# A change to a kernel

A Trainium2 kernel in raw Bass. Each change is traced through the code before it is run; then its result is given, and at the end why.

## The inputs

From the reference program:

~~~python
D_MODEL = 1024
BATCH = 1
SEQ = 2048
DEPTH = 1
N_MIXERS = 2
N_POOL_LAYERS = (DEPTH + N_MIXERS - 1) // N_MIXERS
N_LRU_LAYERS = DEPTH // N_MIXERS
N_META = 16
POOL_WINDOWS = (2, 4, 8, 16)
N_POOL_GROUPS = len(POOL_WINDOWS)
POOL_GROUP = D_MODEL // N_POOL_GROUPS
LRU_WIDTH = D_MODEL
LRU_HEADS = 4
LRU_HEAD_DIM = LRU_WIDTH // LRU_HEADS
LRU_C = 8.0
CONV_WIDTH = 4
CONV_LEFT = 1
N_DIRS = 2
N_EXPERTS = 16
CAPACITY_FACTOR = 2
D_EXPERT = 2048
RMS_EPS = 1e-6
kernel_name = "hybrid_pool_rglru_ec_moe_encoder"
_drawn_inputs = setup_inputs
def setup_inputs(seed: int = 0) -> dict:
    key = jax.random.key(seed)
    ks = jax.random.split(key, 20)
    f32 = jnp.float32
    nrm = lambda k, s: jax.random.normal(k, s, f32)
    R, H, hd = LRU_WIDTH, LRU_HEADS, LRU_HEAD_DIM
    a8 = jax.random.uniform(ks[12], (N_LRU_LAYERS, N_DIRS, R), f32, 0.9, 0.999)
    s = a8 ** (1.0 / LRU_C)
    lam = jnp.log(s) - jnp.log1p(-s)
    return {
        "x": nrm(ks[0], (BATCH, SEQ, D_MODEL)),
        "meta_tokens": nrm(ks[1], (N_META, D_MODEL)),
        "norm_mix": 1.0 + 0.02 * nrm(ks[2], (DEPTH, D_MODEL)),
        "norm_ffn": 1.0 + 0.02 * nrm(ks[3], (DEPTH, D_MODEL)),
        "norm_final": 1.0 + 0.02 * nrm(ks[4], (D_MODEL,)),
        "pool_w": nrm(ks[5], (N_POOL_LAYERS, N_POOL_GROUPS, POOL_GROUP, POOL_GROUP)) * POOL_GROUP ** -0.5,
        "pool_scale": 1.0 + 0.02 * nrm(ks[6], (N_POOL_LAYERS, D_MODEL)),
        "lru_w_in": nrm(ks[7], (N_LRU_LAYERS, D_MODEL, 2 * R)) * D_MODEL ** -0.5,
        "lru_conv_w": nrm(ks[8], (N_LRU_LAYERS, CONV_WIDTH, R)) * CONV_WIDTH ** -0.5,
        "lru_conv_b": 0.01 * nrm(ks[9], (N_LRU_LAYERS, R)),
        "lru_w_gates": nrm(ks[10], (N_LRU_LAYERS, N_DIRS, 2, H, hd, hd)) * hd ** -0.5,
        "lru_b_gates": 0.01 * nrm(ks[11], (N_LRU_LAYERS, N_DIRS, 2, H, hd)),
        "lru_lambda": lam,
        "lru_w_out": nrm(ks[13], (N_LRU_LAYERS, R, D_MODEL)) * R ** -0.5,
        "router_w": nrm(ks[14], (DEPTH, D_MODEL, N_EXPERTS)) * D_MODEL ** -0.5,
        "moe_w_gate": nrm(ks[15], (DEPTH, N_EXPERTS, D_MODEL, D_EXPERT)) * D_MODEL ** -0.5,
        "moe_w_up": nrm(ks[16], (DEPTH, N_EXPERTS, D_MODEL, D_EXPERT)) * D_MODEL ** -0.5,
        "moe_w_down": nrm(ks[17], (DEPTH, N_EXPERTS, D_EXPERT, D_MODEL)) * D_EXPERT ** -0.5,
    }
def setup_inputs(seed=0):
    import zlib
    import numpy as np
    out = dict(_drawn_inputs(seed))
    spreads = {}
    factors = {'meta_tokens': 6.924,
     'norm_mix': 3.501,
     'norm_ffn': 4.969,
     'norm_final': 2.862,
     'pool_scale': 3.45}
    for name, (base, spread) in spreads.items():
        noise = np.random.default_rng([zlib.crc32(name.encode()), seed]).standard_normal(out[name].shape)
        drawn = base * np.exp(spread * noise) if base else spread * noise
        out[name] = __import__('jax').numpy.asarray(drawn.astype(out[name].dtype))
    for name, factor in factors.items():
        out[name] = (out[name] * factor).astype(out[name].dtype)
    return out
~~~

## The kernel

This version passes the check below. Parts that the changes do not touch are left out, as marked.

~~~python
from contextlib import ExitStack
import numpy as np
import concourse.bass as bass
from concourse import mybir
D = 1024
SEQ = 2048
META = 16
T = SEQ + META
NE = 16
CAP = 2 * T // NE
F = 2048
WINDOWS = (2, 4, 8, 16)
G = len(WINDOWS)
GD = D // G
EPS = 1e-6
P = 128
# ... lines 17 to 20 left out
NT = -(-(T - 2 * HALO) // STEP)
LAST = T - P
NFIN = SEQ // P
NEG_SLOT = -1000.0
QUAD = 32
# ... lines 26 to 29 left out
ROUNDS = 5
HALF_BITS = 3 * ROUNDS
UNITS = (float(1 << HALF_BITS), 1.0)
STEPS = tuple(tuple(unit * DIGIT ** (ROUNDS - 1 - j) for j in range(ROUNDS)) for unit in UNITS)
KEYS_V = 10
COUNT_V = 8 * 112
COUNT_A = T - COUNT_V
LEFT = CAP - 256
TOK_BLOCKS = ((0, 128), (128, 128), (256, LEFT))
SMALL_ROWS = KD * LEFT
# ... lines 40 to 47 left out
    hi = P if c == NT - 1 else P - HALO
    return lo, hi
def constant_columns():
    cols = {}
# ... lines 52 to 58 stand in the diff
def constants():
    cols, n = constant_columns()
    a = np.zeros((P, n), np.float32)
    def put(name, v):
        a[:, cols[name][0]:cols[name][1]] = np.asarray(v, np.float32).reshape(P, -1)
    pool = np.zeros((P, 3, G, P), np.float64)
    for kind, start in enumerate((0, STEP, LAST)):
        for g, win in enumerate(WINDOWS):
            for j in range(P):
                t = start + j
                lo, hi = max(t - win // 2, 0), min(t + win - win // 2, T)
                rows = np.arange(max(lo, start), min(hi, start + P)) - start
                pool[rows, kind, g, j] += 1.0 / (hi - lo)
                pool[j, kind, g, j] -= 1.0
    put("pool", pool)
    put("ident", np.eye(P))
    k = np.arange(P)
    put("tri", -(k[:, None] >= k[None, :]).astype(np.float32))
    put("same_expert", (k[:, None] % NE) == (k[None, :] % NE))
    put("first", k[:, None] == np.arange(NE)[None, :])
    slots = np.append(np.arange(256), 256 + np.arange(SMALL_ROWS) % LEFT)
    put("slots", np.broadcast_to(slots - SLOT0, (P, PICKED)))
    reset = np.ones((P, NE, NT))
    reset[:, :, 0] = 0
    put("reset", reset)
    valid = np.zeros((P, NT))
    tok = np.zeros((P, NT))
    for c in range(NT):
        lo, hi = tile_valid(c)
        valid[lo:hi, c] = 1
        tok[:, c] = tile_start(c) + k
    put("valid", valid)
# ... lines 91 to 96 stand in the diff
    put("far", FAR + k)
    rank = k // NE
    search = np.zeros((P, 2, ROUNDS + 1))
    for half, steps in enumerate(STEPS):
        search[:, half, 0] = rank * steps[0] - UNITS[half] / 2
        for j, step in enumerate(steps):
            below = steps[j + 1] if j + 1 < ROUNDS else 0.0
            search[:, half, j + 1] = rank * (below - step) - step
    put("search", search)
    return a
def encoder_kernel(nc: bass.Bass, x, meta_tokens, norm_mix, norm_ffn, norm_final, pool_w, pool_scale,
                   router_w, moe_w_gate, moe_w_up, moe_w_down, consts, out):
    f32, f32r = mybir.dt.float32, mybir.dt.float32r
    bf16, i32 = mybir.dt.bfloat16, mybir.dt.int32
# ... lines 111 to 113 left out
    ds = bass.ds
    cols, NCONST = constant_columns()
    POOL_COLS = cols["pool"][1]
    h_acc = nc.dram_tensor("h_acc", [T, D], f32, kind="Internal").ap()
    h_halves = h_acc.rearrange("t (m c) -> (t m) c", c=512)
# ... lines 119 to 126 left out
    with ctx:
        def sb(name, shape, dt, where=ctx):
            return where.enter_context(nc.sbuf_tensor(name, shape, dt))
        def sem(name):
            return ctx.enter_context(nc.semaphore(name))
# ... lines 132 to 139 left out
        slot_rows = sb("slot_rows", [P, NE, NT], i32)
        aff_kept = sb("aff_kept", [P, NE, NT], f32)
        slot_now = sb("slot_now", [P, NT], i32)
        pair_now = sb("pair_now", [P, NT, 2], i32)
        listed_rows = sb("listed_rows", [P, 3, 2], i32)
        far = sb("far", [P, 1], f32)
        listed = sb("listed", [P, 3, 5], f32)
        picked = sb("picked", [P, 2, NE, NT], bf16)
        tile_cum = sb("tile_cum", [P, 2, NE, NT], f32)
        need = sb("need", [P, NE], f32)
        rank = sb("rank", [P, 2, NE, NT], f32)
# ... lines 151 to 157 stand in the diff
        ones = sb("ones", [P, P], f32)
        ones_b = sb("ones_b", [P, P], bf16)
        tri_b = sb("tri_b", [P, P], bf16)
        phase12 = ExitStack()
# ... lines 162 to 171 left out
        rw_wide = sb("rw_wide", [P, KD, QUAD], f32, phase1)
# ... lines 173 to 209 left out
        idx = sb("idx", [P, 3], i32)
# ... lines 211 to 213 left out
        idx_now = sb("idx_now", [P, 3], i32)
        gates_now = sb("gates_now", [P, 3], f32)
        idx_small = sb("idx_small", [P, 1], i32)
        idx_chunk = sb("idx_chunk", [P, 1], i32)
# ... lines 218 to 224 left out
        silu = sb("silu", [P, 4, CAP], f32)
        hid = sb("hid", [P, 2, CAP], f32)
        y_rows = sb("y_rows", [P, 2, D], f32)
        x_rows = sb("x_rows", [P, 2, D], f32)
        hid_left = sb("hid_left", [P, KF, LEFT], f32)
# ... lines 230 to 237 stand in the diff
        junk = sb("junk", [P, D], f32)
        y_more = sb("y_more", [P, D], f32)
        y_t = sb("y_t", [P, KD, CAP], f32)
        h_rows = sb("h_rows", [P, 3, D], f32)
        fin_rows = [x_rows[:, 0], x_rows[:, 1], x_more[:]]
        last_rows = [y_rows[:, 0], y_rows[:, 1], y_more[:]]
# ... lines 244 to 249 left out
        meta_far = sb("meta_far", [P, 3], i32)
        idx_out = sb("idx_out", [P, 3], i32)
        bank = ctx.enter_context(nc.psum_tensor("bank", [P, 8, 512], f32))
        def const(name):
            a, b = cols[name]
# ... lines 255 to 263 left out
        def split_view(idx, last=False):
# ... lines 265 to 293 left out
        loaded_c = sem("loaded_c")
# ... lines 295 to 351 left out
        list_ready = sem("list_ready")
        list_kept = sem("list_kept")
# ... lines 354 to 358 left out
        carrier_set = sem("carrier_set")
        gathered = [sem(f"gathered{b}") for b in range(3)]
        x_turned = sem("x_turned")
# ... lines 362 to 368 left out
        y_t_done = sem("y_t_done")
        y_turned = sem("y_turned")
        hid_left_done = sem("hid_left_done")
# ... lines 372 to 385 stand in the diff
        last_setup = sem("last_setup")
        last_placed = sem("last_placed")
        last_added = sem("last_added")
        last_squared = sem("last_squared")
# ... lines 390 to 394 left out
        last_stored = sem("last_stored")
        block = ctx.enter_context(nc.Block())
        SMALL = 8
# ... lines 398 to 409 stand in the diff
            if i < KD // 2:
                return bank[:, at + i, :].rearrange("p (k t) -> p k t", k=2)
            return bank[:, at, 0:SMALL_ROWS].rearrange("p (k t) -> p k t", k=KD)
# ... lines 413 to 421 left out
        def _(sp):
            def load_tile(t, s, rows=None):
                src = x2[ds(STEP * t - META, P), :] if rows is None else rows
                sp.dma_start(h_in[:, s, :], src).then_inc(loaded_h[s], 16)
            sp.dma_start(h_in[0:META, 0, :], meta_tokens).then_inc(loaded_h[0], 16)
            sp.dma_start(h_in[META:P, 0, :], x2[0:P - META, :]).then_inc(loaded_h[0], 16)
            def load_kind(kind, done):
                at = slice(kind * G * P, (kind + 1) * G * P)
                sp.dma_start(cst[:, at], consts[:, at]).then_inc(done, 16)
            load_kind(0, loaded_kind0)
            sp.dma_start(ident[:], consts[:, cols["ident"][0]:cols["ident"][1]]).then_inc(loaded_nmix, 16)
            sp.dma_start(nmix_rows[:], norm_mix[0].rearrange("(k p) -> k p", p=P)).then_inc(loaded_nmix, 16)
            load_tile(1, 1)
            load_kind(1, loaded_kind1)
            sp.dma_start(pscale[:], pool_scale[0].partition_broadcast(P)).then_inc(loaded_pw[0], 16)
            pool_w_v = pool_w[0].rearrange("g (k p) d -> p (g k) d", p=P)
            for i in range(2):
                half = slice(KD // 2 * i, KD // 2 * (i + 1))
                sp.dma_start(pw[:, half], pool_w_v[:, half]).then_inc(loaded_pw[i], 16)
            load_tile(2, 2)
            sp.dma_start(nffn[:], norm_ffn[0].partition_broadcast(P)).then_inc(loaded_c, 16)
            sp.dma_start(rw[:], router_w[0].rearrange("(k p) e -> p k e", p=P)).then_inc(loaded_c, 16)
# ... lines 444 to 450 stand in the diff
            sp.dma_start(cst[:, POOL_COLS:], consts[:, POOL_COLS:]).then_inc(loaded_c, 16)
            sp.dma_start(nfin[:], norm_final.partition_broadcast(P)).then_inc(loaded_c, 16)
            def tile_out(i0, j, load=None):
# ... lines 454 to 460 left out
                sp.wait_ge(mixed, upto(i0, j, 0))
                sp.dma_start(h_acc[ds(row0 + lo, hi - lo), :], h_mid[lo:hi, s, :]).then_inc(stored_h[s], 16)
                if load is not None:
                    load(i0 + 4 + BODY * j, i0 % 4)
                sp.wait_ge(normed, upto(i0, j, 0))
                sp.dma_start(u_rows[ds(row0 + lo, hi - lo), :], u_out[lo:hi, s, :]).then_inc(stored_u[s], 16)
            def load_last_tile(t, s):
                load_tile(t, s, x2[LAST - META:SEQ, :])
# ... lines 469 to 480 left out
            for m in range(4, SLOTS):
                if m == LAST_SLOTS:
                    for s in range(2):
                        sp.wait_ge(stored_h[s], 16 * ((NT + 1 - s) // 2))
                        sp.wait_ge(stored_u[s], 16 * ((NT + 1 - s) // 2))
                    sp.wait_ge(part_routed, NT)
# ... lines 487 to 502 left out
            with sp.Fori(0, NE - 1) as n:
                for m in range(SLOTS, 24):
                    sp.wait_ge(split_lo, QE * n + 2 * (m - SLOTS) + 2)
# ... lines 506 to 509 left out
                for m in range(SLOTS):
                    k = 2 * m + 1
                    if k in SPLIT_LATER:
                        sp.wait_ge(split_lo, QE * n + 32 + k + 1)
                    else:
                        sp.wait_ge(left_done, 32 * n + 2 * k + 2)
                    gate_up_piece(n + 1, m)
            for m in range(SLOTS, 24):
                there = m - SLOTS if m < SLOTS + LAST_SLOTS else m - LAST_SLOTS
                sp.wait_ge(split_lo, QE * (NE - 1) + 2 * there + 2)
# ... lines 520 to 524 left out
        def _(pool):
            nc.gpsimd.memset(carrier[:], 0.0).then_inc(carrier_set, 1)
            pool.wait_ge(carrier_set, 1)
            nc.gpsimd.memset(ones[:], 1.0).then_inc(setup_p, 1)
            nc.gpsimd.memset(ones_b[:], 1.0).then_inc(setup_p, 1)
            nc.gpsimd.memset(rw_wide[:], 0.0).then_inc(rw_widened, 1)
            nc.gpsimd.memset(slot[:], NEG_SLOT).then_inc(setup_p, 1)
            nc.gpsimd.memset(vals[:], 0.0).then_inc(setup_p, 1)
# ... lines 533 to 542 stand in the diff
                nc.gpsimd.tensor_copy(vals[:, 0:NT, k], const(name)).then_inc(vals_done, 1)
            nc.gpsimd.tensor_copy(pair_now[:, :, 0], const("tok")).then_inc(list_copied, 1)
            def carry_wait():
                nc.gpsimd.tensor_tensor(carrier[:, 0:1], carrier[:, 1:2], carrier[:, 1:2], ALU.mult)\
                  .then_inc(carrier_set, 1)
            def gather(first=False):
                for b in range(2):
                    pool.indirect_dma_start(x_rows[:, b, :], None, u_rows,
                                            bass.IndirectOffsetOnAxis(ap=idx[:, b:b + 1], axis=0))\
                        .then_inc(gathered[b], 16)
                if first:
                    pool.wait_ge(list_ready, 3)
                pool.indirect_dma_start(x_left[0:SMALL_ROWS, :], None, u_chunks,
                                        bass.IndirectOffsetOnAxis(ap=idx_chunk[0:SMALL_ROWS, :], axis=0))\
# ... lines 557 to 572 left out
            def send_list(n):
# ... lines 574 to 580 left out
                for c in range(NT):
                    pool.wait_ge(quarters, QE * n + c + 10)
                    pool.wait_ge(carrier_set, CARRIES * n + 1 + c)
                    carry_wait()
# ... lines 585 to 588 left out
                pool.wait_ge(carrier_set, CARRIES * n + 1 + NT)
                carry_wait()
                with nc.allow_non_contiguous_dma(reason="a list of pairs"):
                    pool.dma_start(listed_rows[:, 0:2, :], list_rows[0:256, :].rearrange("(b p) v -> p b v", p=P))\
                        .then_inc(list_read, 16)
                    for t in range(LEFT):
                        pool.dma_start(listed_rows[t:SMALL_ROWS:LEFT, 2, :],
# ... lines 596 to 600 left out
            pool.wait_ge(list_ready, 1)
# ... lines 602 to 604 left out
            with pool.Fori(0, NE - 1) as n:
                send_list(n)
                pool.wait_ge(list_ready, 3 * n + 6)
                pool.wait_ge(carrier_set, CARRIES * n + 2 + NT)
# ... lines 609 to 636 stand in the diff
            pool.wait_ge(last_setup, 3)
            def invert_final(t, s, turns):
                pool.wait_ge(fin_squared, t + 1)
                nc.gpsimd.tensor_tensor(fin[:, s, 1:2], fin[:, s, 0:1], eps_sum[:, 0:1], ALU.add)\
                  .then_inc(fin_raised, 1)
                pool.wait_ge(fin_raised, t + 1)
                pool.wait_ge(fin_scaled, 3 * turns)
# ... lines 644 to 649 left out
            for b, (_, k) in enumerate(TOK_BLOCKS):
                pool.indirect_dma_start(h_rows[0:k, b, :], None, h_acc,
                                        bass.IndirectOffsetOnAxis(ap=idx[0:k, b:b + 1], axis=0))\
                    .then_inc(last_gathered, 16)
            for r in range(3, NFIN // 3):
# ... lines 655 to 659 left out
            nc.gpsimd.tensor_tensor(early_ss[:, 0], part_ss[:, 0], part_ss[:, 1], ALU.add).then_inc(early_summed, 1)
            pool.wait_ge(early_summed, 1)
            nc.gpsimd.tensor_tensor(early_ss[:, 1], early_ss[:, 0], eps_sum[:], ALU.add).then_inc(early_summed, 1)
            pool.wait_ge(early_summed, 2)
            pool.wait_ge(last_squared, 9)
            nc.gpsimd.tensor_tensor(early_ss[:, 2], part_ss[:, 2], early_ss[:, 1], ALU.add).then_inc(early_summed, 1)
            for s in range(3):
                pool.wait_ge(fin_stored[s], 16 * len(range(s, NFIN, 3)))
# ... lines 668 to 675 left out
        def _(act):
            def root(dst, src, done):
                nc.scalar.activation(dst, src, ACT.Sqrt, bias=eps[:, 0:1], scale=1.0 / D).then_inc(done, 1)
# ... lines 679 to 689 left out
            def step(i0, j):
# ... lines 691 to 714 left out
                if here(-2):
# ... lines 716 to 718 left out
                    nc.scalar.activation(u_t[:], two_banks(4), ACT.Copy).then_inc(turned_out, 1)
            square_in(-1, 0, 1)
            step(-1, 0)
            for k in range(0, KD, 4):
                act.wait_ge(weights_scaled, k + 4)
                nc.scalar.activation(pw_hi[:, k:k + 4], pw[:, k:k + 4], ACT.Copy).then_inc(weights_hi, 1)
# ... lines 725 to 735 left out
            nc.scalar.activation(key[:, 0, KEYS_V:NT], many_keys(0, KEYS_V, NT), ACT.Copy).then_inc(keyed_a, 1)
            def key_out(i, b):
                act.wait_ge(key_turned, 5 * i + b + 1)
                for src, dst in key_columns(i, b):
                    nc.scalar.activation(dst, src, ACT.Copy).then_inc(key_out_a, 1)
# ... lines 741 to 744 left out
            for half in range(2):
                if half == 1:
                    act.wait_ge(merged, 2)
                for j in range(ROUNDS):
                    g = ROUNDS * half + j
                    act.wait_ge(cand_done, g + 1 + half)
                    nc.scalar.activation(marks_a[:], key_t[:, half, COUNT_V:], ACT.Sign, bias=cand[:, 0:1],
                                         scale=-1.0, accum_out=signs[:]).then_inc(signed, 1)
                    if half == 0 and j > 0:
                        key_out(1, j - 1)
                if half == 0:
                    key_out(1, ROUNDS - 1)
            for a in range(3):
                act.wait_ge(loaded_w[a // 2], 16)
                nc.scalar.activation(w_hi[:, a], quarter_view(a // 2, a % 2), ACT.Copy).then_inc(split_hi, 1)
            nc.scalar.preload_act_table(ACT.Silu)
            def split_ahead(n, a, last=False):
# ... lines 762 to 764 left out
                act.wait_ge(loaded_w[slot_of(piece, last)], loads_of(n, piece, last))
                act.wait_ge(quarters, QE * n + a - 3)
                nc.scalar.activation(w_hi[:, a % 4], split_view(a, last), ACT.Copy).then_inc(split_hi, 1)
# ... lines 768 to 774 stand in the diff
            def store_final(t, s):
                act.wait_ge(fin_scaled, t + 1)
                nc.scalar.dma_start(out[0, ds(P * t, P), :], fin_rows[s]).then_inc(fin_stored[s], 16)
            def reload_final(t, s, turns):
# ... lines 779 to 791 stand in the diff
            for i in range(XT):
                round_x(i, i + 1, 4)
            def rows_out(n):
                act.wait_ge(scattered, 48 * n)
                act.wait_ge(list_kept, 3 * n + 3)
                act.wait_ge(quarters, QE * n + QE)
                for f in range(4):
                    b_, half = f // 2, f % 2
                    nc.scalar.activation(y_rows[:, b_, half * 512:half * 512 + 512], bank[:, 4 + f, :], ACT.Copy,
                                         scale=gates_now[:, b_:b_ + 1]).then_inc(y_rows_done, 1)
            def gate_up(n, b, with_finals=False, rows_of=None):
                for q in range(8):
                    split_ahead(n, 8 * b + q + 3, with_finals)
                    if q == 0 and rows_of is not None:
                        rows_out(rows_of)
                    fc = 2 * (q // 4) + q % 2
                    if q % 4 < 2:
                        act.wait_ge(quarters, QE * n + 8 * b + q + 1)
                        act.wait_ge(hid_done, KF * n + 4 * b)
                        nc.scalar.activation(silu[:, fc], bank[:, q % 4, 0:CAP], ACT.Silu)\
                          .then_inc(silu_done, 1)
                    else:
                        act.wait_ge(hid_done, KF * n + 4 * b + fc + 1)
                        if not with_finals:
                            nc.scalar.activation(hid_left[:, 4 * b + fc], hid[:, fc % 2, 256:CAP], ACT.Copy)\
                              .then_inc(hid_left_done, 1)
                        nc.scalar.activation(hid_hi[:, 4 * b + fc], hid[:, fc % 2], ACT.Copy).then_inc(hid_hi_done, 1)
                    if with_finals:
                        finals(8 * (b - 1) + q)
            def square_last(f):
                part_, b_ = f // 3, f % 3
                cols_, k = LAST_PARTS[part_][0], TOK_BLOCKS[b_][1]
                act.wait_ge(last_added, f + 1)
                if f > 0:
                    act.wait_ge(last_squared, f)
                nc.scalar.activation(junk[0:k, cols_], last_rows[b_][0:k, cols_], ACT.Square,
                                     accum_out=part_ss[0:k, part_, b_:b_ + 1]).then_inc(last_squared, 1)
            def root_last(b_):
                k = TOK_BLOCKS[b_][1]
                act.wait_ge(early_summed, 3)
                act.wait_ge(last_squared, 10 + b_)
                nc.scalar.activation(last_root[0:k, b_:b_ + 1], part_ss[0:k, 3, b_:b_ + 1], ACT.Sqrt,
                                     bias=early_ss[0:k, 2, b_:b_ + 1]).then_inc(last_rooted, 1)
            def down(n):
                for k in range(KF):
                    split_ahead(n, 32 + k + 3)
                    if 8 <= k < 8 + XT:
                        round_x(k - 8, XT * n + XT + k - 7)
            def last_down(n):
# ... lines 841 to 855 stand in the diff
                    gate_up(n, b)
# ... lines 857 to 867 stand in the diff
            last_down(NE - 1)
            for b in range(3):
                square_last(9 + b)
                root_last(b)
        @block.vector
        def _(dve):
            nc.vector.memset(eps[:], EPS).then_inc(setup_v, 1)
            def make_band(i0, j, a):
                s = (i0 + a) % 4
                kind = 1 if not isinstance(j, int) else {0: 0, NT - 1: 2}.get(i0 + a, 1)
# ... lines 878 to 882 left out
                nc.vector.tensor_scalar(band[:, s % 2, :], const("pool")[:, kind * G * P:(kind + 1) * G * P],
                                        inv1[:, s:s + 1], None, ALU.mult).then_inc(banded, 1)
            def step(i0, j, banded_before=False):
# ... lines 886 to 900 left out
                if here(-1):
# ... lines 902 to 908 left out
                    nc.vector.scalar_tensor_tensor(out=u_out[:, s % 2, :], in0=h_mid[:, s % 2, :],
                                                   scalar=inv2[:, s:s + 1], in1=nffn[:], op0=ALU.mult,
                                                   op1=ALU.mult).then_inc(normed, 1)
                if here(0):
# ... lines 913 to 917 left out
                    nc.vector.tensor_tensor(h_mid[:, s, :], two_banks(2), h_in[:, i0 % 4, :],
                                            ALU.add).then_inc(mixed, 1)
# ... lines 920 to 926 left out
            def scale_weights(i):
                dve.wait_ge(loaded_pw[i], 32 - 16 * i)
                for k in range(4 * i, 4 * i + 4):
                    g = k // 2
                    nc.vector.scalar_tensor_tensor(out=pw[:, k, :], in0=pw[:, k, :], scalar=nmix[:, k:k + 1],
                                                   in1=pscale[:, g * GD:(g + 1) * GD], op0=ALU.mult,
                                                   op1=ALU.mult).then_inc(weights_scaled, 1)
# ... lines 934 to 940 left out
            for i in range(FIRST):
                if i == 1:
                    dve.wait_ge(loaded_c, 16 * SMALL)
# ... lines 944 to 982 left out
            def search(half, j):
                g = ROUNDS * half + j
                dve.wait_ge(cand_done, g + 1 + half)
                nc.vector.tensor_scalar(marks_v[:], key_t[:, half, 0:COUNT_V], cand[:, 0:1], None,
                                        ALU.is_ge, ALU.add, accum_out=count[:]).then_inc(counted, 1)
# ... lines 988 to 998 left out
                nc.vector.scalar_tensor_tensor(out=cand[:], in0=bank[:, 5, 0:1], scalar=STEPS[half][j],
                                               in1=ahead[:], op0=ALU.mult, op1=ALU.add).then_inc(cand_done, 1)
# ... lines 1001 to 1005 left out
            dve.wait_ge(cand_done, ROUNDS + 1)
# ... lines 1007 to 1009 left out
            for span in (slice(COUNT_V, T), slice(0, COUNT_V)):
                nc.vector.scalar_tensor_tensor(out=key_t[:, 1, span], in0=key_t[:, 0, span],
                                               scalar=middle[:, 0:1], in1=key_t[:, 1, span],
                                               op0=ALU.subtract, op1=ALU.add).then_inc(merged, 1)
# ... lines 1014 to 1017 left out
            dve.wait_ge(cand_done, 2 * ROUNDS + 2)
# ... lines 1019 to 1053 left out
            def find_first_slots():
# ... lines 1055 to 1067 left out
                link(nc.vector.scalar_tensor_tensor(out=slot[:, 0:NT], in0=chosen[:, 0], scalar=SLOT_SHIFT,
                                                    in1=place[:, 0], op0=ALU.mult, op1=ALU.add))
# ... lines 1070 to 1076 left out
            def read_first_list():
# ... lines 1078 to 1080 left out
                nc.vector.scalar_tensor_tensor(out=idx[:, 0:2], in0=listed[:, 0:2, 0], scalar=16.0,
                                               in1=listed[:, 0:2, 1], op0=ALU.mult, op1=ALU.add)\
                  .then_inc(list_ready, 1)
                nc.vector.tensor_copy(listed[0:SMALL_ROWS, 2], bank[0:SMALL_ROWS, 4, 0:5]).then_inc(list_v, 1)
                dve.wait_ge(list_v, 2)
                nc.vector.scalar_tensor_tensor(out=idx[:, 2:3], in0=listed[:, 2, 0:1], scalar=16.0,
                                               in1=listed[:, 2, 1:2], op0=ALU.mult, op1=ALU.add)\
# ... lines 1088 to 1094 stand in the diff
            def read_list(m):
                dve.wait_ge(list_kept, 3 * m)
                dve.wait_ge(list_read, 16 * READS * m)
                for landed in gathered:
# ... lines 1099 to 1105 stand in the diff
                    n, a = n + 1, a - 48
                dve.wait_ge(split_hi, QE * n + a + 1)
                if not last and a - 32 in SPLIT_LATER:
                    dve.wait_ge(left_done, 32 * n + 2 * (a - 32) + 2)
                nc.vector.tensor_tensor(w_lo[:, a % 4], split_view(a, last), w_hi[:, a % 4].bitcast(f32),
                                        ALU.subtract).then_inc(split_lo, 1)
            def rest_of_x(i, count_, at=0):
                dve.wait_ge(x_hi_done, count_)
                nc.vector.tensor_tensor(x_part(x_lo, i), turned_x(i, at), x_part(x_hi, i).bitcast(f32),
                                        ALU.subtract).then_inc(x_lo_done, 1)
            def add_left(n, step_):
                j = LEFT_STEPS.get(step_)
                if j is None:
                    return
                k, t = j // LEFT, j % LEFT
# ... lines 1121 to 1124 left out
                if k % 2 == 1 and t == LEFT - 1 and k not in SPLIT_LATER:
# ... lines 1126 to 1147 left out
            def final_tile(t):
                s = t % 3
                dve.wait_ge(fin_inverted, t + 1)
                nc.vector.scalar_tensor_tensor(out=fin_rows[s], in0=fin_rows[s],
                                               scalar=fin[:, s, 2:3],
                                               in1=nfin[:], op0=ALU.mult, op1=ALU.mult).then_inc(fin_scaled, 1)
            def gate_up(n, b, with_finals=False, left_of=None):
                for q in range(8):
                    fc = 2 * (q // 4) + q % 2
                    if q % 4 >= 2:
                        dve.wait_ge(quarters, QE * n + 8 * b + q + 1)
                        dve.wait_ge(silu_done, KF * n + 4 * b + fc + 1)
                        nc.vector.tensor_tensor(hid[:, fc % 2], silu[:, fc], bank[:, q % 4, 0:CAP],
                                                ALU.mult).then_inc(hid_done, 1)
                    split_rest(n, 8 * b + q + 3, with_finals)
                    if q % 4 >= 2:
                        dve.wait_ge(hid_hi_done, KF * n + 4 * b + fc + 1)
                        nc.vector.tensor_tensor(hid_lo[:, 4 * b + fc], hid[:, fc % 2],
                                                hid_hi[:, 4 * b + fc].bitcast(f32), ALU.subtract)\
                          .then_inc(hid_lo_done, 1)
                    if left_of is not None:
# ... lines 1169 to 1176 stand in the diff
                    gate_up(n, b)
                split_rest(n, 35)
                dve.wait_ge(scattered, 48 * n)
                dve.wait_ge(y_rows_done, 4 * n)
# ... lines 1181 to 1188 stand in the diff
                        split_rest(n, 32 + k + 3)
                    add_left(n, 32 + k)
                    if 8 <= k < 8 + XT:
                        rest_of_x(k - 8, XT * n + XT + k - 7)
                gate_up(n + 1, 0, left_of=n)
            n = NE - 1
            dve.wait_ge(list_ready, 3 * NE)
            nc.vector.tensor_scalar(meta_far[:], idx[:], float(META), 4096.0, ALU.is_lt, ALU.mult)\
              .then_inc(last_placed, 1)
            dve.wait_ge(last_placed, 1)
            nc.vector.scalar_tensor_tensor(out=idx_out[:], in0=idx[:], scalar=-float(META), in1=meta_far[:],
                                           op0=ALU.add, op1=ALU.add).then_inc(last_placed, 1)
            nc.vector.tensor_scalar(nfin[:], nfin[:], float(D) ** 0.5, None, ALU.mult).then_inc(last_placed, 1)
            dve.wait_ge(last_placed, 3)
            for b in range(1, 4):
                gate_up(n, b, with_finals=True)
            def add_last(f):
                part_, b_ = f // 3, f % 3
                cols_, k = LAST_PARTS[part_][0], TOK_BLOCKS[b_][1]
                width = cols_.stop - cols_.start
                dve.wait_ge(y_turned, f + 1)
                nc.vector.scalar_tensor_tensor(out=last_rows[b_][0:k, cols_],
                                               in0=bank[0:k, LAST_PARTS[part_][1][b_], 0:width],
                                               scalar=gates[0:k, b_:b_ + 1], in1=h_rows[0:k, b_, cols_],
                                               op0=ALU.mult, op1=ALU.add).then_inc(last_added, 1)
            def weigh_last(f):
                cols_, k = LAST_PARTS[f // 3][0], TOK_BLOCKS[f % 3][1]
                dve.wait_ge(last_added, f + 1)
                nc.vector.tensor_tensor(h_rows[0:k, f % 3, cols_], last_rows[f % 3][0:k, cols_], nfin[0:k, cols_],
                                        ALU.mult).then_inc(last_weighted, 1)
            def scale_last(b_):
                k = TOK_BLOCKS[b_][1]
                dve.wait_ge(last_rooted, b_ + 1)
                nc.vector.reciprocal(last_inv[0:k, b_:b_ + 1], last_root[0:k, b_:b_ + 1]).then_inc(last_inverted, 1)
                dve.wait_ge(last_inverted, b_ + 1)
# ... lines 1224 to 1239 stand in the diff
                for b in range(3):
                    add_last(3 * part_ + b)
                for b in range(3):
                    weigh_last(3 * part_ + b)
# ... lines 1244 to 1246 left out
        def _(pe):
# ... lines 1248 to 1261 left out
            def step(i0, j):
# ... lines 1263 to 1277 left out
                if here(-3):
# ... lines 1279 to 1284 left out
                    for k in range(KD):
                        quad = slice(QUAD * (k % 4), QUAD * (k % 4) + QUAD)
# ... lines 1287 to 1303 left out
                if here(-3):
                    pe.wait_ge(part_out, upto(i0, j, -3))
                    mm(bank[:, 6, ds(NE * (i0 - 3) + (BODY * NE) * j, NE)], partial[:, (i0 - 3) % 2, :],
                       const("fold"), True, True).then_inc(routed, 1)
# ... lines 1308 to 1311 left out
            for i in range(-1, FIRST):
                if i == 2:
                    pe.wait_ge(loaded_c, 16 * SMALL)
# ... lines 1315 to 1341 left out
            mm(bank[:, 5, 0:NE], ones[:], thr_diag[:], True, True).then_inc(thr_spread, 1)
            def prefixes(e0, e1, done, at):
                span = slice(e0 * NT, e1 * NT)
                for k in range(2):
                    pe.wait_ge(picked_done, done + k + 1)
                    src = picked[:, k, e0:e1].rearrange("p e c -> p (e c)")
                    mm(bank[:, at + 2 + k, span], ones_b[:], src, True, True).then_inc(prefixed, 1)
                    mm(bank[:, at + k, span], tri_b[:], src, True, True).then_inc(prefixed, 1)
# ... lines 1350 to 1359 left out
            def turn_pair(i, at=0):
# ... lines 1361 to 1364 left out
                last.then_inc(x_turned, 1)
            def turn_left(m, at=0):
                pe.wait_ge(x_lo_done, XT * m + 1)
                turn_block(bank[:, at, 0:P], x_left[:]).then_inc(x_turned, 1)
# ... lines 1369 to 1380 left out
            for b in range(2):
                pe.wait_ge(gathered[b], 16)
                for k in range(KD):
                    at = k % 2 * 256 + b * P
                    last = turn_block(bank[:, 4 + k // 2, at:at + P], x_rows[:, b, k * P:(k + 1) * P])
                    if b == 1 and k % 2 == 1:
                        last.then_inc(x_turned, 1)
            pe.wait_ge(gathered[2], 16)
            turn_left(0, 4)
            pe.wait_ge(x_lo_done, XT)
# ... lines 1391 to 1397 left out
            def down_row(n, k):
                pe.wait_ge(split_lo, QE * n + 32 + k + 1)
                if k == 0:
                    pe.wait_ge(hid_lo_done, KF * n + KF - 4)
                    pe.wait_ge(y_rows_done, 4 * n)
                    pe.wait_ge(quad_done, n)
# ... lines 1404 to 1437 left out
            def turn_last(part_):
                cols_, banks = LAST_PARTS[part_]
                pe.wait_ge(y_t_done, cols_.stop // P)
                for b, (s0, k) in enumerate(TOK_BLOCKS):
                    if part_ > 1:
                        pe.wait_ge(last_added, 3 * (part_ - 2) + b + 1)
# ... lines 1444 to 1447 left out
            with pe.Fori(0, NE - 1) as n:
# ... lines 1449 to 1461 left out
                pe.wait_ge(x_lo_done, XT * n + 2 * XT)
# ... lines 1463 to 1467 left out
            pe.wait_ge(quad_done, NE - 1)
# ... lines 1469 to 1494 left out
~~~

## The check

Each version is built for the chip and then run in the instruction-level simulator with its race detector on. The run must end, and the outputs must be finite and agree with the reference within bounds. A version can fail by a data race, a semaphore race, a deadlock, NaN or inf, wrong values, a read of memory that it has not written, or a refusal by the build. The simulator fills memory that was never written with NaN and refuses most reads of bytes that still belong to an earlier tile.

## Change 1, to the kernel above

~~~diff
--- before.py
+++ after.py
@@ -52,7 +52,7 @@
     at = 0
     for name, n in (("pool", 3 * G * P), ("ident", P), ("tri", P), ("same_expert", P), ("first", NE),
                     ("slots", PICKED), ("reset", NE * NT), ("valid", NT), ("valid_m1", NT),
-                    ("tok_hi", NT), ("tok_lo", NT), ("chunk", 1), ("fold", NE), ("far", 1), ("tok", NT), ("search", 2 * (ROUNDS + 1))):
+                    ("tok_hi", NT), ("tok_lo", NT), ("chunk", 1), ("quad", 2 * LEFT), ("fold", NE), ("far", 1), ("tok", NT), ("search", 2 * (ROUNDS + 1))):
         cols[name] = (at, at + n)
         at += n
     return cols, at
@@ -91,6 +91,8 @@
     put("valid_m1", valid - 1)
     put("tok_hi", tok // 16)
     put("chunk", k // LEFT)
+    quad = np.arange(2 * LEFT)
+    put("quad", np.where(k[:, None] == quad % LEFT, quad // LEFT, 3 * T))
     put("tok_lo", tok % 16)
     put("fold", (k % QUAD)[:, None] == np.arange(NE)[None, :])
     put("tok", tok)
@@ -151,7 +153,12 @@
         chosen = sb("chosen", [P, NE, NT], f32)
         place = sb("place", [P, NE, NT], f32)
         reset = sb("reset", [P, NE * NT], f32)
-        chunk = sb("chunk", [P, 1], f32)
+        chunk_quad = sb("chunk_quad", [P, 1 + 2 * LEFT], f32)
+        chunk = chunk_quad[:, 0:1]
+        quad = chunk_quad[:, 1:]
+        quad_i = sb("quad_i", [P, 2 * LEFT], i32)
+        idx_quad = sb("idx_quad", [P, 1], i32)
+        gate_quad = sb("gate_quad", [P, 1], f32)
         eps = sb("eps", [P, 1], f32)
         carrier = sb("carrier", [P, 2], f32)
         x_left = sb("x_left", [P, P], f32)
@@ -230,8 +237,6 @@
         all_but_last = ExitStack()
         acc_left = sb("acc_left", [P, LEFT, D], f32, all_but_last)
         y_quad = sb("y_quad", [P, 512], f32, all_but_last)
-        y_four = sb("y_four", [2 * LEFT, 512], f32, all_but_last)
-        y_small = sb("y_small", [2 * LEFT, 512], f32, all_but_last)
         raw_more = sb("raw_more", [P, SLOTS - LAST_SLOTS, 8 * 256], f32, all_but_last)
         all_but_last.close()
         x_more = sb("x_more", [P, D], f32)
@@ -372,14 +377,14 @@
         left_done = sem("left_done")
         folded = sem("folded")
         quad_done = sem("quad_done")
-        quad_packed = sem("quad_packed")
-        small_done = sem("small_done")
+        quad_set = sem("quad_set")
         y_rows_done = sem("y_rows_done")
         scattered = sem("scattered")
         fin_squared = sem("fin_squared")
         fin_raised = sem("fin_raised")
         fin_inverted = sem("fin_inverted")
         fin_scaled = sem("fin_scaled")
+        fin_first = [sem(f"fin_first{s}") for s in range(3)]
         fin_loaded = [sem(f"fin_loaded{s}") for s in range(3)]
         fin_stored = [sem(f"fin_stored{s}") for s in range(3)]
         last_gathered = sem("last_gathered")
@@ -398,12 +403,13 @@
         LIST_BANKS = (6, 7, 4)
         XT = KD // 2 + 1
         READS = 3
+        FIN_STEP = 6
         LAST_PARTS = ((slice(0, 512), (4, 5, 6)), (slice(512, 768), (7, 0, 1)),
                       (slice(768, 896), (4, 5, 6)), (slice(896, D), (7, 0, 1)))
         CARRIES = NT + 5
         LEFT_STEPS = {20: 0, 21: 1, 22: 2, 23: 3, 24: 4, 25: 5, 26: 6, 28: 7, 29: 8, 30: 9,
                       **{32 + i: 10 + i for i in range(16)},
-                      48: 26, 49: 27, 50: 28, 52: 29, 53: 30, 54: 31}
+                      48: 26, 49: 27, 50: 28, 51: 29, 52: 30, 53: 31}
         LEFT_AT = {j: step_ for step_, j in LEFT_STEPS.items()}
         SPLIT_LATER = tuple(k for k in range(1, KF, 2) if 32 + k - 3 > LEFT_AT[2 * k + 1])
         def turned_x(i, at):
@@ -444,7 +450,7 @@
             load_kind(2, loaded_c)
             load_tile(3, 3)
             with nc.allow_non_contiguous_dma(reason="a column"):
-                sp.dma_start(chunk[:], consts[:, cols["chunk"][0]:cols["chunk"][1]]).then_inc(loaded_c, 16)
+                sp.dma_start(chunk_quad[:], consts[:, cols["chunk"][0]:cols["quad"][1]]).then_inc(loaded_c, 16)
             with nc.allow_non_contiguous_dma(reason="a column"):
                 sp.dma_start(far[:], consts[:, cols["far"][0]:cols["far"][1]]).then_inc(loaded_c, 16)
             sp.dma_start(reset[:], consts[:, cols["reset"][0]:cols["reset"][1]]).then_inc(loaded_c, 16)
@@ -533,10 +539,14 @@
             nc.gpsimd.memset(listed[:], 0.0).then_inc(setup_p, 1)
             nc.gpsimd.memset(x_left[:], 0.0).then_inc(setup_p, 1)
             nc.gpsimd.memset(listed_rows[:], 0).then_inc(setup_p, 1)
+            nc.gpsimd.memset(idx_quad[:], 3 * T).then_inc(quad_set, 1)
+            nc.gpsimd.memset(gate_quad[:], 0.0).then_inc(quad_set, 1)
+            pool.wait_ge(quad_set, 2)
             pool.wait_ge(loaded_c, 16 * SMALL)
             pool.wait_ge(rw_widened, 1)
             nc.gpsimd.tensor_copy(rw_wide[:, :, 0:NE], rw[:]).then_inc(rw_widened, 1)
             nc.gpsimd.tensor_copy(tri_b[:], const("tri")).then_inc(setup_p, 1)
+            nc.gpsimd.tensor_copy(quad_i[:], quad).then_inc(quad_set, 1)
             nc.gpsimd.tensor_copy(iota[:], const("slots")).then_inc(setup_p, 1)
             pool.wait_ge(setup_p, 9)
             for k, name in enumerate(("tok_hi", "tok_lo")):
@@ -609,28 +619,36 @@
                 pool.wait_ge(x_turned, XT * n + XT)
                 carry_wait()
                 gather()
+                pool.wait_ge(list_kept, 3 * n + 3)
+                pool.wait_ge(scattered, 48 * n)
+                pool.wait_ge(carrier_set, CARRIES * n + 3 + NT)
+                carry_wait()
+                pool.wait_ge(carrier_set, CARRIES * n + 4 + NT)
+                for j in range(2 * LEFT):
+                    at = slice(QUAD * j, QUAD * j + LEFT)
+                    pool.wait_ge(quad_set, 4 * LEFT * n + 3 + 2 * j)
+                    nc.gpsimd.tensor_tensor(idx_quad[at, :], idx_small[0:LEFT, :], quad_i[0:LEFT, j:j + 1], ALU.add)\
+                      .then_inc(quad_set, 1)
+                    pool.wait_ge(quad_set, 4 * LEFT * n + 4 + 2 * j)
+                    nc.gpsimd.tensor_tensor(gate_quad[at, :], gates_now[0:LEFT, 2:3], ones[0:LEFT, 0:1], ALU.mult)\
+                      .then_inc(quad_set, 1)
+                pool.wait_ge(quad_set, 4 * LEFT * (n + 1) + 3)
                 pool.wait_ge(y_rows_done, 4 * n + 4)
-                pool.wait_ge(list_kept, 3 * n + 3)
-                pool.wait_ge(carrier_set, CARRIES * n + 3 + NT)
-                pool.wait_ge(scattered, 48 * n)
+                pool.wait_ge(carrier_set, CARRIES * n + 4 + NT)
                 carry_wait()
                 for b in range(2):
                     pool.indirect_dma_start(h_acc, bass.IndirectOffsetOnAxis(ap=idx_now[:, b:b + 1], axis=0),
                                             y_rows[:, b, :], None, compute_op=ALU.add).then_inc(scattered, 16)
                 pool.wait_ge(quad_done, n + 1)
-                pool.wait_ge(carrier_set, CARRIES * n + 4 + NT)
-                carry_wait()
-                pool.dma_start(y_four[:], y_quad[0:P:QUAD, :]).then_inc(quad_packed, 16)
-                pool.wait_ge(quad_packed, 16 * n + 16)
-                nc.gpsimd.tensor_tensor(y_small[:], y_four[:],
-                                        gates_now[0:2 * LEFT, 2:3].broadcast_to([2 * LEFT, 512]),
-                                        ALU.mult).then_inc(small_done, 1)
-                pool.wait_ge(small_done, n + 1)
                 pool.wait_ge(carrier_set, CARRIES * n + 5 + NT)
                 carry_wait()
-                pool.indirect_dma_start(h_halves, bass.IndirectOffsetOnAxis(ap=idx_small[0:2 * LEFT, :], axis=0),
-                                        y_small[:], None, compute_op=ALU.add).then_inc(scattered, 16)
+                pool.indirect_dma_start(h_halves, bass.IndirectOffsetOnAxis(ap=idx_quad[:, 0:1], axis=0),
+                                        y_quad[:], None, bounds_check=2 * T - 1, oob_is_err=False,
+                                        compute_op=ALU.add).then_inc(scattered, 16)
             pool.wait_ge(scattered, 48 * (NE - 1))
+            pool.wait_ge(x_turned, XT * NE)
+            for s in range(3):
+                pool.dma_start(fin_rows[s], h_acc[P * s + META:P * s + META + P, :]).then_inc(fin_first[s], 16)
             nc.gpsimd.memset(minus_half[:], -0.5).then_inc(last_setup, 1)
             nc.gpsimd.memset(part_ss[:], 1.0).then_inc(last_setup, 1)
             nc.gpsimd.memset(eps_sum[:], D * EPS).then_inc(last_setup, 1)
@@ -768,7 +786,10 @@
             def load_final(t, s):
                 nc.scalar.dma_start(fin_rows[s], h_acc[ds(P * t + META, P), :]).then_inc(fin_loaded[s], 16)
             def square_final(s, turns):
-                act.wait_ge(fin_loaded[s], 16 * turns + 16)
+                if turns == 0:
+                    act.wait_ge(fin_first[s], 16)
+                else:
+                    act.wait_ge(fin_loaded[s], 16 * turns)
                 act.wait_ge(fin_raised, 3 * turns)
                 nc.scalar.activation(junk[:], fin_rows[s], ACT.Square,
                                      accum_out=fin[:, s, 0:1]).then_inc(fin_squared, 1)
@@ -779,13 +800,15 @@
                 act.wait_ge(fin_stored[s], 16 * turns + 16)
                 load_final(t + 3, s)
             def finals(step_):
-                if step_ % 2 == 0 and step_ // 2 < NFIN:
-                    square_final(step_ // 2 % 3, step_ // 2 // 3)
-                if step_ % 2 == 1 and step_ // 2 < NFIN:
-                    store_final(step_ // 2, step_ // 2 % 3)
-                    before = step_ // 2 - 1
-                    if 0 <= before < NFIN - 3:
-                        reload_final(before, before % 3, before // 3)
+                t = (step_ - FIN_STEP) // 2
+                if step_ % 2 == 0 and 0 <= t < NFIN:
+                    square_final(t % 3, t // 3)
+                if step_ % 2 == 1 and 0 <= t < NFIN - 1:
+                    store_final(t, t % 3)
+                if step_ % 2 == 1 and 0 <= t - 1 < NFIN - 3:
+                    reload_final(t - 1, (t - 1) % 3, (t - 1) // 3)
+                if step_ == FIN_STEP + 2 * NFIN:
+                    store_final(NFIN - 1, (NFIN - 1) % 3)
             def round_x(i, done, at=0):
                 act.wait_ge(x_turned, done)
                 nc.scalar.activation(x_part(x_hi, i), turned_x(i, at), ACT.Copy).then_inc(x_hi_done, 1)
@@ -841,15 +864,19 @@
                 for q in range(16):
                     if q + 3 < 16:
                         split_ahead(n, 32 + q + 3, True)
+                    if q == 14:
+                        finals(24 + q)
                     if q % 4 >= 2:
                         m = 2 * (q // 4) + q % 2
                         act.wait_ge(quarters, QE * n + 32 + q + 1)
                         nc.scalar.activation(y_t[:, m], bank[:, m % 4, 0:CAP], ACT.Copy).then_inc(y_t_done, 1)
-                    finals(24 + q)
-                    if 12 <= q <= 14:
+                    if q != 14:
+                        finals(24 + q)
+                    part_ = {11: 0, 13: 1, 14: 2}.get(q)
+                    if part_ is not None:
                         act.wait_ge(last_setup, 2)
                         for b in range(3):
-                            square_last(3 * (q - 12) + b)
+                            square_last(3 * part_ + b)
             gate_up(0, 0)
             with act.Fori(0, NE - 1) as n:
                 for b in range(1, 4):
@@ -857,11 +884,8 @@
                 down(n)
                 gate_up(n + 1, 0, rows_of=n)
                 act.wait_ge(folded, n + 1)
-                act.wait_ge(quad_packed, 16 * n)
-                nc.scalar.activation(y_quad[:], bank[:, 4, :], ACT.Copy).then_inc(quad_done, 1)
-            act.wait_ge(scattered, 48 * (NE - 1))
-            for s in range(3):
-                load_final(s, s)
+                act.wait_ge(quad_set, 4 * LEFT * (n + 1) + 3)
+                nc.scalar.activation(y_quad[:], bank[:, 4, :], ACT.Copy, scale=gate_quad[:, 0:1]).then_inc(quad_done, 1)
             for b in range(1, 4):
                 gate_up(NE - 1, b, with_finals=True)
             nc.scalar.preload_act_table(ACT.Sqrt)
@@ -1088,7 +1112,7 @@
                   .then_inc(list_v, 1)
                 dve.wait_ge(list_v, 3)
                 nc.vector.scalar_tensor_tensor(out=idx_chunk[:], in0=idx[:, 2:3], scalar=float(KD),
-                                               in1=chunk[:], op0=ALU.mult, op1=ALU.add).then_inc(list_ready, 1)
+                                               in1=chunk, op0=ALU.mult, op1=ALU.add).then_inc(list_ready, 1)
                 nc.vector.tensor_tensor(part[:], listed[:, :, 4], listed[:, :, 3], ALU.add).then_inc(list_v, 1)
                 dve.wait_ge(list_v, 4)
                 nc.vector.tensor_tensor(gates[:], part[:], listed[:, :, 2], ALU.add).then_inc(list_ready, 1)
@@ -1099,7 +1123,7 @@
                     dve.wait_ge(landed, 16 * m)
                 nc.vector.tensor_copy(idx[:], listed_rows[:, :, 0]).then_inc(list_ready, 1)
                 nc.vector.scalar_tensor_tensor(out=idx_chunk[:], in0=listed_rows[:, 2, 0:1], scalar=float(KD),
-                                               in1=chunk[:], op0=ALU.mult, op1=ALU.add).then_inc(list_ready, 1)
+                                               in1=chunk, op0=ALU.mult, op1=ALU.add).then_inc(list_ready, 1)
                 nc.vector.tensor_copy(gates[:], listed_rows[:, :, 1].bitcast(f32)).then_inc(list_ready, 1)
             def split_rest(n, a, last=False):
                 if a >= 48:
@@ -1169,8 +1193,8 @@
                         add_left(left_of, 48 + q)
                     if not with_finals and b > 0:
                         add_left(n, 8 * b + q)
-                    if with_finals and q % 2 == 0:
-                        final_tile(4 * (b - 1) + q // 2)
+                    if with_finals and q % 2 == 0 and 8 * (b - 1) + q >= FIN_STEP:
+                        final_tile((8 * (b - 1) + q - FIN_STEP) // 2)
             gate_up(0, 0)
             with dve.Fori(0, NE - 1) as n:
                 for b in range(1, 4):
@@ -1181,8 +1205,7 @@
                 dve.wait_ge(list_ready, 3 * n + 3)
                 nc.vector.tensor_copy(idx_now[:], idx[:]).then_inc(list_kept, 1)
                 nc.vector.tensor_copy(gates_now[:], gates[:]).then_inc(list_kept, 1)
-                nc.vector.scalar_tensor_tensor(out=idx_small[:], in0=idx[:, 2:3], scalar=2.0, in1=chunk[:],
-                                               op0=ALU.mult, op1=ALU.add).then_inc(list_kept, 1)
+                nc.vector.tensor_scalar(idx_small[:], idx[:, 2:3], 2.0, None, ALU.mult).then_inc(list_kept, 1)
                 read_list(n + 1)
                 for k in range(KF):
                     if k > 0:
@@ -1224,16 +1247,18 @@
                 dve.wait_ge(last_weighted, 10 + b_)
                 nc.vector.tensor_scalar(h_rows[0:k, b_, :], h_rows[0:k, b_, :], last_inv[0:k, b_:b_ + 1], None,
                                         ALU.mult).then_inc(last_scaled, 1)
-            dve.wait_ge(last_gathered, 48)
             for q in range(16):
                 if q + 3 < 16:
                     split_rest(n, 32 + q + 3, True)
-                if q % 2 == 0 and 12 + q // 2 < NFIN:
-                    final_tile(12 + q // 2)
+                if q % 2 == 0 and (24 + q - FIN_STEP) // 2 < NFIN - 1:
+                    final_tile((24 + q - FIN_STEP) // 2)
+                if q == 9:
+                    dve.wait_ge(last_gathered, 48)
                 if 9 <= q < 12:
                     add_last(q - 9)
             for f in range(3, 6):
                 add_last(f)
+            final_tile(NFIN - 1)
             for f in range(6):
                 weigh_last(f)
             for part_ in range(2, 4):
~~~

### Trace

1. Hunks in order.
 - `constant_columns`/`constants`: adds `quad`, 4 columns (LEFT = 258 − 256 = 2).
 - Tensors: `chunk_quad` [P,5] replaces `chunk`; `quad_i`, `idx_quad`, `gate_quad` added; `y_four`, `y_small` removed, so `raw_more` and what overlays it shift.
 - Semaphores: `quad_packed`, `small_done` out; `quad_set`, `fin_first[3]` in.
 - `FIN_STEP = 6`; `LEFT_STEPS` tail becomes 48..53.
 - SP: one load covers chunk and quad.
 - Pool: memsets, `quad_i` copy, building of `idx_quad`/`gate_quad`, scatter straight from `y_quad`, first three final loads.
 - ACT: `square_final`, `finals`, `last_down` reordered; `y_quad` scaled; old final loads removed.
 - DVE: `in1=chunk`, `final_tile` schedule, `idx_small`, `last_gathered` wait, `final_tile(NFIN - 1)`.

2. Constants. `chunk` and `quad` are adjacent, so `consts[:, cols["chunk"][0]:cols["quad"][1]]` is 5 columns, matching `chunk_quad`. There is still one increment on `loaded_c`, so the total behind `16 * SMALL` holds. Pool reads `quad` after that wait. The `quad = slice(...)` in PE's `step` is local to that function.

3. Do the scatter indices name the right rows? Row 32j+r gets `idx_small[r]` plus j//2 if r = j%2, else plus 3T = 6192. Limit is 2T−1 = 4127, so only four rows remain: 0 (token 0, half 0), 33 (token 1, half 0), 64 (token 0, half 1), 97 (token 1, half 1). Other rows keep the memset 6192. The removed lines took rows 0, 32, 64, 96. Rows 33 and 97 are right if the fold gives all 32 rows of a quadrant one sum; the fold matmul is left out, so this stays unproved. The whole-bank copy `bank[:, 4, :]` is consistent with it. The live indices are distinct if the two tokens are, so the Trainium skill's warning on repeated scatter indices does not bite.

4. Operands of the Pool building. Inputs start at partition 0, outputs at 0, 32, 64, 96; all SBUF, int32 + int32 to int32, fp32 × fp32. No PSUM. `ones` precedes the `setup_p` 9 wait. `idx_small` and `gates_now` come with `list_kept` 3n+3, which is waited.

5. `quad_set` counts. Two memsets give 2 and `quad_i` gives 3. At n = 0 the waits are 3,4,5,...,10, then 11 = 8+3. At n = 7 they start at 59 and end at 67; at n = 14 they start at 115 and end at 123. They match. ACT waits the same final value before reading `gate_quad`. Pool's rewrite next trip follows `quad_done` n and `scattered` 48n. ACT's rewrite of `y_quad` follows `scattered` 48n in `rows_out`.

6. Carries. Each trip still has three after `send_list`, at 2+NT, 3+NT (moved up), 4+NT, and 5+NT counting the one before `gather`; the end is CARRIES(n+1)+1. Closed.

7. Does Pool's earlier wait on `list_kept` 3n+3 deadlock? DVE makes it before `read_list(n + 1)`, and Pool has already waited `list_ready` 3n+6, which comes later on DVE. Closed.

8. Final loads. Pool waits `scattered` 720 and `x_turned` 80 (5 × 16), so `x_rows` is free and `acc_left` under `x_more` has been folded. ACT's later reloads follow `fin_stored`, itself behind `fin_first`, so losing ACT's `scattered` wait leaves no gap. `fin_loaded[s]` at 16·turns fits because turn 0 moved to `fin_first`.

9. Overlay. Without 4 KiB, `raw_more` starts at 10 KiB of the scope, so `y_more` (8 to 12 KiB) now overlies its first 2 KiB. `y_more` is written by `add_last` at q ≥ 9 of the last down; the split of the last `raw_more` piece is far earlier on DVE's queue and confirmed to PE by `split_lo`. No finding.

10. `finals` by hand. Step 6 squares tile 0; 7 stores it; 9 stores 1 and reloads slot 0 with tile 3. Step 34 (q=10) squares 14; 35 (q=11) stores 14; 36 (q=12) squares 15; 38 (q=14) stores 15. DVE does tiles 0..8 in `gate_up`, 9..14 at q = 0..10, and 15 after `add_last(5)`. All sixteen are covered.

11. Deadlock in the tail? ACT at q=11 waits `last_added` 3; DVE reaches `add_last(2)` at q=11 with splits to 46, which ACT issued at the top of q=11. `final_tile(14)` needs the q=10 square, already issued. ACT at q=13 needs `last_added` 6, with split 47 issued at q=12. At q=14 the store needs `final_tile(15)`, behind adds 3..5 that q=14's later copy does not feed. PE's `turn_last` call positions are left out, but the old DVE order already required `y_turned` 3 before split 47. No cycle is seen.

12. `junk` on ACT. `square_final` writes all of `junk`; `square_last` writes `junk[0:k, cols_]`. Before, the last `square_final` was at step 30 (q=6) and its completion was confirmed by `store_final` on `fin_scaled`, before any `square_last`. Now q=11 runs `square_last(0..2)` and q=12 runs `square_final(0, 5)` for tile 15. Is the write of `square_last(2)` to `junk[0:2, 0:512]` finished first? `square_last(2)` raises `last_squared` to 3. The waits before the next write are those of `split_ahead(…, 47)` (`quarters`, `loaded_w`), `fin_loaded[0]` 80 from a load issued at q=9, and `fin_raised` 15 from Pool's tile 14. None comes from `last_squared` 3.

13. The reverse meeting: at q=13 `square_last(3)` writes `junk[:, 512:768]` after tile 15's square. It waits `last_added` 4 and `last_squared` 3. `add_last(3)` on DVE runs before `final_tile(NFIN - 1)`, so neither carries `fin_squared` 16. This too is unordered.

14. Is queue order enough on ACT? The Trainium skill's PSUM page calls the ScalarE queue strict FIFO, but states no completion order for SBUF writes. The ScalarE page says back-to-back ACTIVATEs overlap by about 93 ns. The kernel itself waits between such writes: `act.wait_ge(last_squared, f)` orders successive `square_last` calls, whose only shared output is `junk`; `carry_wait` and `rw_widened` do the same on Pool. The detector's rule is not printed, so this remains likely rather than certain.

15. Weighing. Index arithmetic, counts and tail order close, apart from the unseen fold. The one gap is the write-after-write on `junk`, met first at q=11/q=12 and again at q=13. `junk` values are never used, so numbers would stay right; a detector that demands completion between overlapping same-engine writes would report it. The forecast is a data race.

Verdict before the run: it fails with a data race (chance of passing: 32 in 100).

### Result

The version failed with a data race.

~~~text
RaceCondition: Single-core race (core 0)
WRITE(junk) without proper synchronization with prior op WRITE(junk) which is Activation instruction #1869, but this WRITE is only synchronized with Activation instructions through #1868.
Prior Instruction I-1991 : ACT Activation wait:S[last_squared]>=2 out=[dt.float32@junk_set:[[1024, 2], [1, 512]], dt.float32@part_ss_set+2:[[12, 2], [1, 1]]] in=[dt.float32@y_more_set:[[1024, 2], [1, 512]], 0, 1, 0] func=ActivationFunctionType.Square  update:S[last_squared]++1
Current Instruction I-1997 : ACT Activation wait:S[fin_raised]>=15 out=[dt.float32@junk_set:[[1024, 128], [1, 1024]], dt.float32@fin_set:[[9, 128], [1, 1]]] in=[dt.float32@x_rows_set:[[2048, 128], [1, 1024]], 0, 1, 0] func=ActivationFunctionType.Square  update:S[fin_squared]++1
~~~

## Trying a fix

Step 12 already found this fault. The prior write, I-1991 on `last_squared` 2, is `square_last(2)` into `junk`; the current one, I-1997 on `fin_raised` 15, is tile 15's square, synchronized only through #1868. The later write needs the earlier one's completion count; step 13's reverse meeting is mended too.

~~~diff
--- before.py
+++ after.py
@@ -792,4 +792,6 @@
                     act.wait_ge(fin_loaded[s], 16 * turns)
                 act.wait_ge(fin_raised, 3 * turns)
+                if 3 * turns + s == NFIN - 1:
+                    act.wait_ge(last_squared, 3)
                 nc.scalar.activation(junk[:], fin_rows[s], ACT.Square,
                                      accum_out=fin[:, s, 0:1]).then_inc(fin_squared, 1)
@@ -848,4 +850,6 @@
                 if f > 0:
                     act.wait_ge(last_squared, f)
+                if f == 3:
+                    act.wait_ge(fin_squared, NFIN)
                 nc.scalar.activation(junk[0:k, cols_], last_rows[b_][0:k, cols_], ACT.Square,
                                      accum_out=part_ss[0:k, part_, b_:b_ + 1]).then_inc(last_squared, 1)
~~~

Tile 15's square now follows `last_squared` 3, and `square_last(3)` follows `fin_squared` 16. Both counts come from ACT instructions issued earlier, so no cycle arises, and no further increment is added. Earlier finals are separated by the `fin_scaled` waits. What remains is a fault the stop hid: the tail after q=12, or wrong values if the left-out fold does not fill rows 33 and 97. Passing is likely. Chance of passing: 82 in 100.

The patched version passed the check.

The run confirms that with the two waits every overlapping write of `junk` that the detector meets is ordered; the patched version was not run on a chip. The patch cures the fault and keeps the change's new order. The `fin_squared` wait had no run alone, so its need is not proven. A separate throwaway output for `square_last` would be another place to mend.

## Why change 1 failed

The rule comes from the message: of two overlapping writes by ScalarE, the later must be ordered after the completion of the earlier, by a wait of its own, through a chain of waits or by an explicit drain; queue order alone is not enough.

In the kernel before the change, tile 15's `store_final` waited `fin_scaled` 16 at q=7, before any `square_last`.

On a chip the values should not suffer (not run): no printed line reads `junk`, and the two `accum_out` targets differ. Only the checker objects.

The trace in hindsight. The forecast was right. Step 12 decided it. Step 14's doubt whether the detector accepts queue order is settled: it does not.

Step 13's second meeting likely exists in the failing version too. The patched version orders it, but no run shows it alone.

Step 6 is false in "three after `send_list`": there are four, waiting at 2+NT, 3+NT, 4+NT and 5+NT, as before the change. Its end count is right.

Step 3 left the fold open and steps 9 and 11 leaned on left-out lines; the patched version's pass, with those parts unchanged, closes them for the simulator.

To carry over. When a reordering interleaves two groups of instructions on one engine (TensorE apart) that share a throwaway output, check that each overlapping write is ordered after the completion of the other group's earlier write, by a wait, a chain of waits or an explicit drain, even if nobody reads the buffer.
